# A change to a kernel

A Trainium2 kernel in raw Bass. Each change is traced through the code before it is run; then its result is given, and at the end why.

## The inputs

From the reference program:

~~~python
D_MODEL = 1024
BATCH = 1
SEQ = 256
DEPTH = 1
PLE_DIM = 256
MIX_WIDTH = D_MODEL
GDN_WIDTH = MIX_WIDTH // 2
HGRN_WIDTH = MIX_WIDTH - GDN_WIDTH
HEAD_DIM = 128
GDN_HEADS = GDN_WIDTH // HEAD_DIM
HGRN_HEADS = HGRN_WIDTH // HEAD_DIM
CONV_WIDTH = 4
GDN_CHUNK = 64
HGRN_CHUNK = 16
D_FF = 4 * D_MODEL
EPS = 1e-6
OFF_GDN_QKV = 0
OFF_GDN_Z = OFF_GDN_QKV + 3 * GDN_WIDTH
OFF_GDN_A = OFF_GDN_Z + GDN_WIDTH
OFF_GDN_B = OFF_GDN_A + GDN_HEADS
OFF_HG_F = OFF_GDN_B + GDN_HEADS
OFF_HG_I = OFF_HG_F + HGRN_WIDTH
OFF_HG_Q = OFF_HG_I + HGRN_WIDTH
OFF_HG_G = OFF_HG_Q + HGRN_WIDTH
IN_COLS = OFF_HG_G + HGRN_WIDTH
N_META = 16
D_MIX = D_MODEL
D_SC = D_MIX // 2
D_CF = D_MIX - D_SC
N_GROUPS_SC = 8
N_GROUPS_CF = 8
SC_WIDTH = 3
CF_WIDTH = 31
D_IN = 3 * D_SC + 2 * D_CF
PEER_HEADS = 8
PEER_N_KEYS = 128
PEER_N_EXPERTS = PEER_N_KEYS * PEER_N_KEYS
PEER_D_KEY = 256
PEER_D_HALF = PEER_D_KEY // 2
PEER_TOPK = 16
PEER_CHUNK = 256
_drawn_inputs = setup_inputs
def setup_inputs(seed=0):
    out = dict(first_inputs(seed))
    for name, value in second_inputs(seed + 1).items():
        if name != "x":
            out[name + "_2"] = value
    return out
def setup_inputs(seed=0):
    import zlib
    import numpy as np
    out = dict(_drawn_inputs(seed))
    spreads = {}
    factors = {'gdn_a_log': 3.465,
     'gdn_dt_bias': 7.044,
     'gdn_norm': 3.982,
     'hgrn_norm': 3.323,
     'post_mix_norm': 2.894,
     'pre_mlp_norm': 3.158,
     'post_mlp_norm': 9.367,
     'ple_norm': 17.365,
     'norm_mix_g_2': 3.244,
     'cf_conv_b_2': 10.276,
     'cf_ln_g_2': 26.144,
     'cf_ln_b_2': 25.012,
     'out_norm_g_sc_2': 29.18,
     'out_norm_g_cf_2': 25.795,
     'norm_ffn_g_2': 19.804,
     'final_norm_g_2': 8.018}
    for name, (base, spread) in spreads.items():
        noise = np.random.default_rng([zlib.crc32(name.encode()), seed]).standard_normal(out[name].shape)
        drawn = base * np.exp(spread * noise) if base else spread * noise
        out[name] = __import__('jax').numpy.asarray(drawn.astype(out[name].dtype))
    for name, factor in factors.items():
        out[name] = (out[name] * factor).astype(out[name].dtype)
    return out
~~~

## The kernel

This version passes the check below. Parts that the changes do not touch are left out, as marked.

~~~python
from contextlib import ExitStack
import concourse.bass as bass
from concourse import mybir
F32 = mybir.dt.float32
U32 = mybir.dt.uint32
F32R = mybir.dt.float32r
BF16 = mybir.dt.bfloat16
ALU = mybir.AluOpType
ACT = mybir.ActivationFunctionType
AX_X = mybir.AxisListType.X
P = 128
D = 1024
T = 256
NT = T // P
KD = D // P
HALF = 512
NH = 4
NC = NH * NT
# ... lines 19 to 21 left out
SC_TAPS, CF_TAPS, GDN_TAPS = 3, 31, 4
NHH = 16
TOPK = 16
PEER_H = 8
N_KEYS = 128
LEVELS = 7
# ... lines 28 to 44 left out
G_PLE = G_MLP + MLP_ROUNDS * 16
G_GATE = G_PLE + 2
G_IN2 = G_GATE + 8
G_OUT2 = G_IN2 + 20
G_WQ = G_OUT2 + 8
G_PEER = G_WQ + 16
# ... lines 51 to 61 stand in the diff
COLS = {}
_at = 0
# ... lines 64 to 69 left out
C_IDENT, C_ONES, C_TRI, C_LAST = 0, 128, 256, 384
# ... lines 71 to 77 left out
NCONST = C_EPS + 1
def two_stack_kernel(nc, x_in, pT_in, consts_in, cols_in, rows_in, small_in, wab_in, meta_in,
                     keys_in, stream_in, out):
    ctx = ExitStack()
    with ctx:
        def sb(name, shape, dt=F32):
            return ctx.enter_context(nc.sbuf_tensor(name, shape, dt))
        def sem(name):
            return ctx.enter_context(nc.semaphore(name))
# ... lines 87 to 94 left out
        h = sb("h", [P, NT, D])
        consts = sb("consts", [P, NCONST])
# ... lines 97 to 107 stand in the diff
            n = 1
            for s in shape:
# ... lines 110 to 131 left out
        normed = area(NT, D)
        rows = area(3, D)
        gates = area(NT, 2, HALF)
# ... lines 135 to 144 left out
        attX = area(NH, P)
# ... lines 146 to 150 left out
        ktail = area(NH, P)
        decay = area(NC, P)
        decayT = area(NC, P)
        lmat = area(NC, P)
        xinv = area(NC, P)
        yinv = area(NC, P)
        lvl = area(NC, P)
        tsb = area(NC, P)
        diag = decay
        totals = [fgate.rearrange("p c n -> p (c n)")]
        for l in range(1, LEVELS):
            at = sum(NC * P >> n for n in range(1, l))
# ... lines 163 to 167 left out
        vnew = arena[:, hg:hg + D].rearrange("p (a b) -> p a b", a=2)
# ... lines 169 to 200 left out
        scores = area(NT * NHH, N_KEYS)
        scores2 = area(N_KEYS)
# ... lines 203 to 208 stand in the diff
        cand2 = area(TOPK * TOPK)
# ... lines 210 to 215 left out
        picked = consts[:, C_TRI:C_TRI + NT * 3 * P].rearrange("p (t j n) -> p t j n", t=NT, j=3)
        ident = consts[:, C_IDENT:C_IDENT + P]
# ... lines 218 to 221 left out
        up_square, up_scale = (sb(name, [P, NT])[:, :] for name in ("up_square", "up_scale"))
        eps_col = consts[:, C_EPS:C_EPS + 1]
        osb_rows = osb.rearrange("p t h e -> p t (h e)")
        transposed = [normed, osb_rows, h, h, normed, normed]
        tr_bank = [0, 0, 4, 0, 0, 0]
        normed_at = [0, None, None, None, 4, 8]
        added_at = [None, None, 0, 4]
        OUT_ORDER = (4, 5, 6, 7, 0, 1, 2, 3)
        SSQ_ORDER = [(0, 0), (0, 2)] + [(n, q) for n in range(1, 8) for q in range(4)]
        OUT_ROWS, MLP_ROWS, GATE_ROWS, OUT2_ROWS, V_ROWS = range(5)
# ... lines 232 to 251 left out
        def halves_of(a, s, odd):
            return a.rearrange("p c (n two s) -> p c n two s", two=2, s=s)[:, :, :, odd, :]
        def half_of(a, s, odd):
            return a.rearrange("p (n two s) -> p n two s", two=2, s=s)[:, :, odd, :]
        def packed(a, c, s):
            return a.rearrange("p (c n s) -> p c n s", c=c, s=s)
        def quad(buf, b):
            return buf[:, 4 * b:4 * b + 4, :]
        def bank4(b):
            return bank[b][:, :].rearrange("p (c n) -> p c n", c=4)
        def over(a, n):
            return a.unsqueeze(1).to_broadcast([P, n, a.shape[-1]])
        def spread(a, n):
            return a.unsqueeze(2).to_broadcast([P, a.shape[-1], n])
# ... lines 266 to 291 left out
        rstd = [mstat[:, 84:86], mstat[:, 86:88]]
# ... lines 293 to 309 left out
        rows_quarter, weighted_done, emb_scaled = sem("rows_quarter"), sem("weighted_done"), sem("emb_scaled")
        act_step, dve_step, pool_step = sem("act_step"), sem("dve_step"), sem("pool_step")
        ssq_done = sem("ssq_done")
        rstd_done = sem("rstd_done")
        normed_done = sem("normed_done")
        tr_full = sem("tr_full")
        tr_hi, tr_lo = sem("tr_hi"), sem("tr_lo")
        fq_out = sem("fq_out")
        tap_out = sem("tap_out")
        conv_out = sem("conv_out")
        silu_out = sem("silu_out")
# ... lines 321 to 327 stand in the diff
        gcum_full, gcum_out, gcdiag, last_full, egc_done = (
            sem("gcum_full"), sem("gcum_out"), sem("gcdiag"), sem("last_full"), sem("egc_done"))
        grow_full, dbias, decays = sem("grow_full"), sem("dbias"), sem("decays")
        kk_full, qk_full, qk_out = sem("kk_full"), sem("qk_full"), sem("qk_out")
        vt_full, vt_out, kt_full, kt_out = sem("vt_full"), sem("vt_out"), sem("kt_full"), sem("kt_out")
        lvl_ready, t_full, t_out, d_full, xy_ready = (
            sem("lvl_ready"), sem("t_full"), sem("t_out"), sem("d_full"), sem("xy_ready"))
        r_ready, vn_full, vn_out, st_full, st_out = (
            sem("r_ready"), sem("vn_full"), sem("vn_out"), sem("st_full"), sem("st_out"))
        ks_full, oa_full, qgain_out, q_scaled = sem("ks_full"), sem("oa_full"), sem("qgain_out"), sem("q_scaled")
        head_sq, hr_done, gates_scaled, hgrn_gated, gdn_gated = (
            sem("head_sq"), sem("hr_done"), sem("gates_scaled"), sem("hgrn_gated"), sem("gdn_gated"))
# ... lines 340 to 352 left out
        qT_out, sc_out, gate_in, gate_exp, picked_done = (
            sem("qT_out"), sem("sc_out"), sem("gate_in"), sem("gate_exp"), sem("picked_done"))
        pk_full, pk_out, hot1_ready, hot2_ready, g_full, w_out = (
# ... lines 356 to 361 stand in the diff
        keys_loaded, scores_full = sem("keys_loaded"), sem("scores_full")
# ... lines 363 to 390 left out
        def _(pe):
# ... lines 392 to 404 left out
            def transposes(n):
                src = transposed[n]
                for t in range(NT):
                    for c in range(2):
# ... lines 409 to 415 stand in the diff
                                                     ident)
# ... lines 417 to 582 left out
            pe.wait_ge(att_out, LEVELS + 1)
            pe.wait_ge(kq_ready, LEVELS + 1)
# ... lines 585 to 591 stand in the diff
            pe.wait_ge(silu_out, 8)
            for c in range(NC):
                mm = nc.tensor.matmul(bank[2 + c // 4][:, (c % 4) * P:(c % 4 + 1) * P], conv_c(4, c), conv_c(4, c),
# ... lines 595 to 601 stand in the diff
                                      start=True, stop=True)
# ... lines 603 to 608 left out
            mm.then_inc(vt_full, 1)
# ... lines 610 to 612 left out
            for c in range(NC):
                mm = nc.tensor.transpose(bank[c // 4][:, (c % 4) * P:(c % 4 + 1) * P], lvl[:, c, :], ident)
            mm.then_inc(t0_full, 1)
            pe.wait_ge(lmat_done, 1)
            for hd in range(NH):
                mm = nc.tensor.transpose(bank[2][:, hd * P:(hd + 1) * P], conv_c(4, 2 * hd), ident)
            mm.then_inc(kt_full, 1)
            pe.wait_ge(vt_out, 1)
            for hd in range(NH):
                v = [ivals[:, t, hd * P:(hd + 1) * P] for t in range(NT)]
                o = slice(hd * P, (hd + 1) * P)
                nc.tensor.matmul(bank[6][:, o], attT[:, 2 * hd, :], v[0], start=True, stop=True)
                nc.tensor.matmul(bank[7][:, o], attX[:, hd, :], v[0], start=True, stop=False)
                mm = nc.tensor.matmul(bank[7][:, o], attT[:, 2 * hd + 1, :], v[1], start=False, stop=True)
            mm.then_inc(ob_full, 1)
            pe.wait_ge(kt_out, 1)
            for l in range(1, LEVELS):
                s = 1 << l
                for b in range(2):
                    pe.wait_ge(xy_ready, 2 * (l - 1) + b + 1)
                    pe.wait_ge(lvl_ready, l + 1)
                    for c in range(4):
# ... lines 635 to 665 stand in the diff
                nc.tensor.matmul(bank[b][:, 0:T], zb, zb.unsqueeze(1).to_broadcast([P, NT, P]), start=True, stop=False)
            pe.wait_ge(st_out, 1)
            heads(3, lambda hd: conv_c(4, 2 * hd + 1), hcol(state)).then_inc(ks_full, 1)
# ... lines 669 to 674 left out
            def out_transposes(blocks):
                for t in range(NT):
                    for k in blocks:
                        at = (k % 2) * T + t * P
                        mm = nc.tensor.transpose(bank[4 + k // 2][:, at:at + P], osb_rows[:, t, k * P:(k + 1) * P], ident)
                        if t and k % 2:
                            mm.then_inc(tr_full, 1)
# ... lines 682 to 690 stand in the diff
                    mm.then_inc(oa_full, 1)
# ... lines 692 to 830 left out
            def key_scores(j):
# ... lines 832 to 834 left out
                for t in range(NT):
                    for hh in (2 * j, 2 * j + 1):
                        at = (2 * t + hh % 2) * P
# ... lines 838 to 852 left out
            with pe.Fori(0, ROUTED // PEER_BODY) as i:
                for j in range(PEER_BODY):
                    g = G_PEER + j
# ... lines 856 to 866 stand in the diff
                if e >= PAIRED + 4:
                    pe.wait_ge(late_out, e - PAIRED - 3)
                out_block(w, bank[4 + e % 4][:, 0:T], slice(0, T))
            def gate_group(s):
                half = s % 2
                pe.wait_ge(hot1_ready, s + 1)
                pe.wait_ge(hot2_ready, s + 1)
                if s >= 2:
                    pe.wait_ge(w_out, s - 1)
# ... lines 876 to 891 stand in the diff
            open_sums()
            with pe.Fori(0, N_KEYS // PEER_BODY - 1) as i:
# ... lines 894 to 905 left out
        def _(act):
            steps = [0]
            def link(ins):
                ins.then_inc(act_step, 1)
                steps[0] += 1
                act.wait_ge(act_step, steps[0])
# ... lines 912 to 917 left out
            def quarter(buf, q):
                return buf[:, q // 2, (q % 2) * HALF:(q % 2 + 1) * HALF]
# ... lines 920 to 925 stand in the diff
            def his(g0, n):
                for g in range(g0, g0 + n):
                    hi(g + S)
# ... lines 929 to 935 left out
            def hi(g, round_=0, per=0):
# ... lines 937 to 940 left out
                nc.scalar.activation(w_hi[:, g % S, :], ring[:, g % R, :], ACT.Copy).then_inc(hi_done, 1)
            act.dma_start(consts[:, C_IDENT:C_ONES], consts_in[:, C_IDENT:C_ONES]).then_inc(ident_in, 16)
            act.dma_start(h[:, 0, :], x_in[0, 0:P, :]).then_inc(x_loaded[0], 16)
            act.dma_start(consts[:, C_ONES:C_TRI], consts_in[:, C_ONES:C_TRI]).then_inc(front_in, 16)
# ... lines 945 to 973 left out
            for m in range(12):
# ... lines 975 to 977 left out
                nc.scalar.activation(conv[:, m, :], bank[4 + (G_QKV + m) % 4][:, 0:T], ACT.Copy,
                                     scale=cols[:, w + 3:w + 4]).then_inc(tap_out, 1)
# ... lines 980 to 1027 left out
            def decay_exps(b):
                act.wait_ge(dbias, b + 1)
                for c in range(4 * b, 4 * b + 4):
                    nc.scalar.activation(decay[:, c, :], tsb[:, c, :], ACT.Exp, scale=-1.0, bias=cc(gbeta, c))
# ... lines 1032 to 1039 stand in the diff
            his(G_G + 1, 1)
            act.wait_ge(tiles_done, G_Z + 4)
            for t in range(NT):
                nc.scalar.activation(gates[:, t, 0, :], bank[6 + t][:, :], ACT.Silu).then_inc(z_out, 1)
            his(G_G + 2, 2)
            act.wait_ge(vt_full, 1)
            for b in range(2):
                ins = nc.scalar.activation(quad(vtok, b), bank4(6 + b), ACT.Copy)
            ins.then_inc(vt_out, 1)
            act.wait_ge(tiles_done, G_G + 4)
            for t in range(NT):
                nc.scalar.activation(gates[:, t, 1, :], bank[4 + t][:, :], ACT.Silu).then_inc(g_out, 1)
            act.wait_ge(kt_full, 1)
            act.wait_ge(egc_done, 1)
            for hd in range(NH):
                ins = nc.scalar.activation(ktail[:, hd, :], bank[2][:, hd * P:(hd + 1) * P], ACT.Copy,
                                           scale=cc(tailc, hd))
            ins.then_inc(kt_out, 1)
            for l in range(1, LEVELS):
                for b in range(2):
                    act.wait_ge(t_full, 2 * (l - 1) + b + 1)
                    nc.scalar.activation(quad(tsb, b), bank4(b), ACT.Copy).then_inc(t_out, 1)
                if l <= NT:
                    act.wait_ge(ob_full, 1)
                    nc.scalar.activation(osb[:, l - 1, NH:8, :], bank4(5 + l), ACT.Copy).then_inc(ob_out, 1)
                elif l <= 2 * NT:
                    t = l - NT - 1
                    act.wait_ge(ob_out, t + 1)
# ... lines 1068 to 1071 left out
            def out_blocks(part):
                for j in range(4 * part, 4 * part + 4):
# ... lines 1074 to 1076 left out
                    nc.scalar.activation(hT_hi[:, k, 0:T], bank[4 + k // 2][:, (k % 2) * T:(k % 2 + 1) * T], ACT.Copy,
                                         scale=block_scale(1, k)).then_inc(tr_hi, 1)
# ... lines 1079 to 1135 left out
            gate_sigmoid(0)
            for q in range(1, 4):
# ... lines 1138 to 1144 stand in the diff
                his(G_IN2 + m, 1)
# ... lines 1146 to 1150 left out
                else:
                    act.wait_ge(u_out, b + 1)
                    nc.scalar.activation(cfacc[:, b, :], u_bank[b][:, 0:T], ACT.Identity,
                                         scale=col("cf_conv", b * CF_TAPS), bias=col("cf_b", b)).then_inc(first_tap, 1)
# ... lines 1155 to 1192 left out
            his(G_OUT2 + 3, 1)
# ... lines 1194 to 1200 stand in the diff
                by_token = scores.rearrange("p (t q) n -> p t q n", t=NT)
# ... lines 1202 to 1204 left out
            for m in range(NHH):
                his(G_WQ + m, 1)
                act.wait_ge(tiles_done, G_WQ + m + 1)
                nc.scalar.activation(qT[:, m, :], bank[4 + m % 4][:, 0:T], ACT.Copy).then_inc(qT_out, 1)
# ... lines 1209 to 1220 left out
            gelu_rounds(0, U_EXP // PEER_BODY)
# ... lines 1222 to 1228 stand in the diff
                src = bank[4 + e % 4]
                if gated:
                    ins = nc.scalar.activation(src[:, 0:gated], src[:, 0:gated], ACT.Gelu_apprx_tanh)
                if gated < T:
# ... lines 1233 to 1250 stand in the diff
                gelu_split(e, T)
                if e == TAIL + 2:
                    act.wait_ge(w_out, GROUPS)
                    wgt_high(0, 0)
                    wgt_high(1, 1)
            act.wait_ge(late_out, N_KEYS - PAIRED)
            with act.Fori(0, N_KEYS // PEER_BODY - 1) as i:
                for j in range(PEER_BODY):
                    hi(G_V + j + S, i, PEER_BODY)
                    act.wait_ge(tiles_done, i * PEER_BODY + (G_V + j + 1))
                    nc.scalar.activation(wgt_hi[:, j % 2, :],
                                         act_all[:, bass.ds(i * PEER_BODY + (j + 2), 1), :].rearrange("p a t -> p (a t)"),
                                         ACT.Copy).then_inc(wgt_step, 1)
            act.wait_ge(wgt_out, N_KEYS - PEER_BODY)
# ... lines 1265 to 1281 left out
        def _(pool):
            steps = [0]
            def link(ins):
                ins.then_inc(pool_step, 1)
                steps[0] += 1
                pool.wait_ge(pool_step, steps[0])
# ... lines 1288 to 1337 left out
            def split(g):
# ... lines 1339 to 1341 left out
                nc.gpsimd.tensor_tensor(w_lo[:, g % S, :], ring[:, g % R, :], w_hi[:, g % S, :].bitcast(F32),
                                        ALU.subtract).then_inc(lo_done, 1)
# ... lines 1344 to 1346 left out
            for b in (2, 3):
                for k in range(DVE_TAPS[b], CF_TAPS):
                    ins = nc.gpsimd.tensor_scalar(tap_diag[:, (b - 2) * (CF_TAPS - DVE_TAPS[2]) + k - DVE_TAPS[b], :],
                                                  ident, col("cf_conv", b * CF_TAPS + k), None, ALU.mult)
# ... lines 1351 to 1356 stand in the diff
            def inverse_root(n, r, rms):
# ... lines 1358 to 1363 left out
            split(G_OUT2 + 4)
# ... lines 1365 to 1370 stand in the diff
                pool.wait_ge(tiles_done, round_ * PEER_BODY + (g - S + 1))
                nc.gpsimd.tensor_tensor(w_lo[:, g % S, :], ring[:, g % R, :], w_hi[:, g % S, :].bitcast(F32),
                                        ALU.subtract).then_inc(lo_done, 1)
# ... lines 1374 to 1381 left out
        def _(dve):
            steps = [0]
            def link(ins):
                ins.then_inc(dve_step, 1)
                steps[0] += 1
                dve.wait_ge(dve_step, steps[0])
            def normalise(n):
# ... lines 1389 to 1394 stand in the diff
            def blocks_out(n):
                for k in range(KD):
# ... lines 1397 to 1400 left out
                    nc.vector.scalar_tensor_tensor(hT_lo[:, k, o], src, block_scale(n, k), hT_hi[:, k, o].bitcast(F32),
                                                   ALU.mult, ALU.subtract).then_inc(tr_lo, 1)
            def lo(g, round_=0, per=0):
# ... lines 1404 to 1406 left out
                nc.vector.tensor_tensor(w_lo[:, g % S, :], ring[:, g % R, :], w_hi[:, g % S, :].bitcast(F32),
                                        ALU.subtract).then_inc(lo_done, 1)
# ... lines 1409 to 1431 left out
            for t in range(NT):
                dve.wait_ge(x_loaded[t], 16)
                half = h[:, t, HALF:D]
# ... lines 1435 to 1552 left out
            for b in range(2):
                dve.wait_ge(qgain_out, b + 1)
                nc.vector.tensor_tensor(quad(tsb, b), bank4(2 + b), over(consts[:, C_BIAS:C_BIAS + P], 4), ALU.add)
                nc.vector.tensor_tensor(quad(lvl, b), bank4(2 + b), over(consts[:, C_BIAST:C_BIAST + P], 4),
                                        ALU.subtract).then_inc(dbias, 1)
# ... lines 1558 to 1567 left out
            nc.vector.tensor_tensor(xinv, over(ident, NC), lvl, ALU.subtract).then_inc(x1_done, 1)
# ... lines 1569 to 1574 left out
            dve.wait_ge(t0_full, 1)
# ... lines 1576 to 1582 stand in the diff
            nc.vector.tensor_tensor(rh[:, 0, :, :], vh[:, 0, :, :], spread(bh[:, 0, :], P), ALU.mult).then_inc(r_ready, 1)
            dve.wait_ge(sp_act, 7)
            dve.wait_ge(rqk_done, 1)
# ... lines 1586 to 1593 stand in the diff
            def gdn_rows(t, src):
# ... lines 1595 to 1599 left out
            def out_blocks(part):
                for j in range(4 * part, 4 * part + 4):
# ... lines 1602 to 1604 left out
                    nc.vector.scalar_tensor_tensor(hT_lo[:, k, 0:T], bank[4 + k // 2][:, (k % 2) * T:(k % 2 + 1) * T],
                                                   block_scale(1, k), hT_hi[:, k, 0:T].bitcast(F32),
# ... lines 1607 to 1632 stand in the diff
                o = slice(hd * P, (hd + 1) * P)
# ... lines 1634 to 1636 left out
                    link(ins)
# ... lines 1638 to 1645 stand in the diff
            out_blocks(1)
# ... lines 1647 to 1700 left out
            for t in range(NT):
                for c in range(2):
                    o = slice(c * HALF, (c + 1) * HALF)
                    dve.wait_ge(gsig_out, 2 * t + c + 1)
                    gate = bank[2 * t + c][:, :]
# ... lines 1706 to 1863 left out
            def ranked(n):
                j, t, hh = n // 4, n % 4 // 2, 2 * (n // 4) + n % 2
                dve.wait_ge(sc_out, j + 1)
                at = t * NHH + hh
# ... lines 1868 to 1886 left out
            for t in range(NT):
                for j, (op, arg) in enumerate(((ALU.logical_shift_right, 4), (ALU.bitwise_and, 15))):
# ... lines 1889 to 1892 left out
                    for half in range(2):
                        hs = slice(half * PEER_H // 2, (half + 1) * PEER_H // 2)
                        shape = [P, PEER_H // 2, TOPK, TOPK]
# ... lines 1896 to 1902 left out
            for t in range(NT):
                link(nc.vector.tensor_reduce(gsum[:, t, :], top[:, t, :, :], axis=AX_X, op=ALU.add))
                link(nc.vector.reciprocal(grec[:, t, :], gsum[:, t, :]))
                nc.vector.tensor_tensor(picked[:, t, 2, :].rearrange("p (h k) -> p h k", h=PEER_H), top[:, t, :, :],
                                        spread(grec[:, t, :], TOPK), ALU.mult).then_inc(picked_done, 1)
# ... lines 1908 to 1924 stand in the diff
                nc.vector.tensor_tensor(act_all[:, 0:to, n], act_all[:, 0:to, n], got[:, 0:to, :], ALU.mult)
                nc.vector.tensor_copy(act_all[:, to:, n], got[:, to:, :]).then_inc(w_out, 1)
            def late(e, groups):
                dve.wait_ge(gel_out, 4 + e + 1)
                dve.wait_ge(w_out, groups)
# ... lines 1930 to 1940 stand in the diff
                    .then_inc(wgt_out, 1)
            for e in range(TAIL, N_KEYS):
# ... lines 1943 to 1998 left out
    for at, name in ((G_I, "i"), (G_Z, "z"), (G_G, "g")):
# ... lines 2000 to 2049 left out
~~~

## The check

Each version is built for the chip and then run in the instruction-level simulator with its race detector on. The run must end, and the outputs must be finite and agree with the reference within bounds. A version can fail by a data race, a semaphore race, a deadlock, NaN or inf, wrong values, a read of memory that it has not written, or a refusal by the build. The simulator fills memory that was never written with NaN and refuses most reads of bytes that still belong to an earlier tile.

## Change 1, to the kernel above

~~~diff
--- before.py
+++ after.py
@@ -51,11 +51,13 @@
 G_END = G_PEER + 2 * N_KEYS
 PEER_BODY = 4
 G_V = G_PEER + N_KEYS
-ROUTED = 56
-U_EXP = 44
+ROUTED = 44
+U_EXP = 36
 GROUPS = T // 4
-PAIRED = ROUTED + 2
-TAIL = PAIRED + GROUPS
+PAIRED = ROUTED + 4
+GROUP_TILE = [PAIRED + n + n // 8 for n in range(GROUPS)]
+GROUP_OF = {e: n for n, e in enumerate(GROUP_TILE)}
+TAIL = GROUP_TILE[-1] + 1
 DVE_TAPS = (CF_TAPS, CF_TAPS, 23, 23)
 assert G_MLP % R == 0 and PEER_BODY % R == 0
 assert ROUTED % PEER_BODY == 0 and U_EXP % PEER_BODY == 0 and TAIL <= N_KEYS
@@ -97,11 +99,16 @@
         cols = sb("cols", [P, NCOLS])
         stat = sb("stat", [P, 128])
         idxT = sb("idxT", [P, 3, T])
-        hot1, hot2 = (consts[:, at:at + 1024].rearrange("p (a n e) -> p a n e", a=2, n=4)
-                      for at in (C_TRI, C_TRI + 1024))
+        hot1 = consts[:, C_TRI:C_TRI + 256].bitcast(BF16).rearrange("p (n e) -> p n e", n=4)
+        hot2 = consts[:, C_TRI + 256:C_TRI + 768].bitcast(BF16).rearrange("p (a n e) -> p a n e", a=2, n=4)
+        hotg = consts[:, C_TRI + 768:C_TRI + 2304].bitcast(BF16).rearrange("p (a i n e) -> p a i n e", a=2, i=3, n=4)
+        part16 = consts[:, C_TRI + 256:C_TRI + 384].bitcast(BF16)
+        part_rest = consts[:, C_TRI + 768:C_TRI + 1024]
         wgt_hi = sb("wgt_hi", [P, 2, T], F32R)
         wgt_lo = sb("wgt_lo", [P, 2, T], F32R)
         metaT = sb("metaT", [P, KD, META])
+        def groups_until(e):
+            return sum(1 for at in GROUP_TILE if at <= e)
         bank = [ctx.enter_context(nc.psum_tensor(f"bank{b}", [P, HALF], F32)) for b in range(8)]
         taken = [0]
         def area(*shape):
@@ -203,6 +210,7 @@
         vals = area(NT * NHH, TOPK)
         idx = area(NT * NHH, TOPK)
         idxf = bank[2][:, :].rearrange("p (t h k) -> p t h k", t=NT, h=NHH)
+        gate_parts = bank[2][:, :].rearrange("p (i t) -> p i t", i=2)
         iota_bank, iota16_bank = bank[3][:, 0:P], bank[3][:, P:P + TOPK]
         cand = area(PEER_H, TOPK * TOPK)
         keys = cand.rearrange("p h n -> p (h n)").rearrange("p (q n) -> p q n", q=NHH)
@@ -321,7 +329,7 @@
         z_out, i_out, g_out, ab_out = sem("z_out"), sem("i_out"), sem("g_out"), sem("ab_out")
         abT_full, abT_out, ab_full = sem("abT_full"), sem("abT_out"), sem("ab_full")
         kq_ready, att_full, att_out, tot_done = sem("kq_ready"), sem("att_full"), sem("att_out"), sem("tot_done")
-        attx_full, attx_out, ob_full, ob_out = sem("attx_full"), sem("attx_out"), sem("ob_full"), sem("ob_out")
+        ob_full, ob_out = sem("ob_full"), sem("ob_out")
         sq_done, nsum_full, nsum_out, rqk_done = sem("sq_done"), sem("nsum_full"), sem("nsum_out"), sem("rqk_done")
         lmat_done, x1_done, t0_full = sem("lmat_done"), sem("x1_done"), sem("t0_full")
         sp_act, sp_dve, gdec_done = sem("sp_act"), sem("sp_dve"), sem("gdec_done")
@@ -356,6 +364,7 @@
             sem("pk_full"), sem("pk_out"), sem("hot1_ready"), sem("hot2_ready"), sem("g_full"), sem("w_out"))
         gel_out, wgt_out = sem("gel_out"), sem("wgt_out")
         hot1_eq, late_out = sem("hot1_eq"), sem("late_out")
+        x_full, x_copied = sem("x_full"), sem("x_copied")
         wab_split, pT_high, pT_split = sem("wab_split"), sem("pT_high"), sem("pT_split")
         mid_step, wgt_step = sem("mid_step"), sem("wgt_step")
         yT_high, yT_ready = sem("yT_high"), sem("yT_ready")
@@ -409,7 +418,7 @@
                         if n in (2, 3):
                             pe.wait_ge(added, added_at[n] + 2 * t + c + 1)
                         else:
-                            pe.wait_ge(normed_done, normed_at[n] + 2 * t + c + 1)
+                            pe.wait_ge(normed_done, normed_at[n] + (NT * 2 if t and n else 2 * t + c + 1))
                         for k in range(4 * c, 4 * c + 4):
                             at = (k % 2) * T + t * P
                             mm = nc.tensor.transpose(bank[tr_bank[n] + k // 2][:, at:at + P], src[:, t, k * P:(k + 1) * P],
@@ -585,7 +594,7 @@
             for hd in range(NH):
                 mm = nc.tensor.matmul(bank[0][:, hd * P:(hd + 1) * P], kdec[:, 2 * hd, :], qdec[:, 2 * hd + 1, :],
                                       start=True, stop=True)
-            mm.then_inc(attx_full, 1)
+            mm.then_inc(att_full, 1)
             pe.wait_ge(i_out, 2)
             rows_of(G_G, 0, 4)
             pe.wait_ge(dbias, 2)
@@ -595,7 +604,7 @@
                                       start=True, stop=True)
             mm.then_inc(kk_full, 1)
             rows_of(G_G, 1, 4)
-            pe.wait_ge(attx_out, 1)
+            pe.wait_ge(att_out, LEVELS + 2)
             pe.wait_ge(egc_done, 1)
             for c in range(NC):
                 mm = nc.tensor.matmul(bank[c // 4][:, (c % 4) * P:(c % 4 + 1) * P], conv_c(4, c), conv_c(0, c),
@@ -635,31 +644,40 @@
                         mm = nc.tensor.matmul(bank[b][:, c * P:(c + 1) * P], levels[l % 2][:, 4 * b + c, :],
                                               yinv[:, 4 * b + c, :], start=True, stop=True)
                     mm.then_inc(t_full, 1)
+                    if l > 1:
+                        for c in range(4):
+                            mm = nc.tensor.transpose(bank[2 + b][:, c * P:(c + 1) * P], yinv[:, 4 * b + c, :], ident)
+                        mm.then_inc(x_full, 1)
                 for b in range(2):
                     pe.wait_ge(t_out, 2 * (l - 1) + b + 1)
+                    if l > 1:
+                        pe.wait_ge(x_copied, 2 * (l - 2) + b + 1)
                     for c in range(4):
                         m, o = 4 * b + c, c * P // 2
                         mm = nc.tensor.matmul(bank[2 + b][:, o:o + P // 2], xinv[:, m, :], half_of(tsb[:, m, :], s, 1),
                                               start=True, stop=True)
-                        if l < LEVELS - 1:
-                            mm = nc.tensor.matmul(bank[2 + b][:, T + o:T + o + P // 2], tsb[:, m, :],
-                                                  half_of(xinv[:, m, :], s, 0), start=True, stop=True)
                     mm.then_inc(d_full, 1)
-            pe.wait_ge(xy_ready, 2 * LEVELS)
             pe.wait_ge(ob_out, 2)
             pe.wait_ge(g_out, 2)
             pe.wait_ge(r_ready, 1)
             pe.wait_ge(qk_out, 1)
-            def heads(b, lhs, rhs_of):
-                for hd in range(NH):
+            def heads(b, lhs, rhs_of, some=range(NH)):
+                for hd in some:
                     mm = nc.tensor.matmul(bank[b][:, hd * P:(hd + 1) * P], lhs(hd), rhs_of(hd), start=True, stop=True)
                 return mm
             def hcol(buf):
                 return lambda hd: buf[:, hd * P:(hd + 1) * P]
-            heads(0, lambda hd: yinv[:, 2 * hd, :], hcol(rhs[:, 0, :])).then_inc(vn_full, 1)
-            pe.wait_ge(vn_out, 1)
-            heads(2, lambda hd: ktail[:, hd, :], hcol(vnew[:, 0, :])).then_inc(st_full, 1)
-            heads(1, lambda hd: decayT[:, 2 * hd, :], hcol(vnew[:, 0, :])).then_inc(oa_full, 1)
+            two_heads = (range(0, 2), range(2, 4))
+            for b in range(2):
+                pe.wait_ge(xy_ready, 2 * LEVELS - 1 + b)
+                heads(6 * b, lambda hd: yinv[:, 2 * hd, :], hcol(rhs[:, 0, :]), two_heads[b]).then_inc(vn_full, 1)
+            for b in range(2):
+                pe.wait_ge(vn_out, 1 + b)
+                mm = heads(2, lambda hd: ktail[:, hd, :], hcol(vnew[:, 0, :]), two_heads[b])
+                if b:
+                    mm.then_inc(st_full, 1)
+                mm = heads(1, lambda hd: decayT[:, 2 * hd, :], hcol(vnew[:, 0, :]), two_heads[b])
+            mm.then_inc(oa_full, 1)
             pe.wait_ge(zeroed, 1)
             zb = zeros[:, :].bitcast(BF16)
             for b in (4, 5):
@@ -682,9 +700,11 @@
             pe.wait_ge(hgrn_gated, 8)
             out_transposes(OUT_ORDER[:4])
             pe.wait_ge(r_ready, 2)
-            heads(0, lambda hd: yinv[:, 2 * hd + 1, :], hcol(rhs[:, 1, :])).then_inc(vn_full, 1)
-            pe.wait_ge(vn_out, 2)
+            for b in range(2):
+                heads(3 * b, lambda hd: yinv[:, 2 * hd + 1, :], hcol(rhs[:, 1, :]), two_heads[b]).then_inc(vn_full, 1)
             for hd in range(NH):
+                if hd % 2 == 0:
+                    pe.wait_ge(vn_out, 3 + hd // 2)
                 mm = nc.tensor.matmul(second_rows(hd), decayT[:, 2 * hd + 1, :], vnew[:, 1, hd * P:(hd + 1) * P],
                                       start=False, stop=hd % 2 == 1)
                 if hd % 2:
@@ -856,11 +876,6 @@
                     pe.wait_ge(hi_done, i * PEER_BODY + (g + 1))
                     pe.wait_ge(gel_out, i * PEER_BODY + j + 1)
                     out_block((g % S, i * PEER_BODY + (g + 1)), bank[4 + j][:, 0:T], slice(0, T))
-            pe.wait_ge(picked_done, NT)
-            for j in range(3):
-                for t in range(NT):
-                    mm = nc.tensor.transpose(bank[j // 2][:, (j % 2) * T + t * P:(j % 2) * T + (t + 1) * P], picked[:, t, j, :], ident)
-            mm.then_inc(pk_full, 1)
             def expert_tile(e):
                 w = tile(G_PEER + e)
                 pe.wait_ge(gel_out, e + 1)
@@ -876,16 +891,21 @@
                 else:
                     pe.wait_ge(pk_out, 1)
                 for n in range(4):
-                    mm = nc.tensor.matmul(bank[half][:, n * P:(n + 1) * P], hot2[:, half, n, :],
-                                          hot1[:, half, n, :], start=True, stop=True)
+                    for i in range(3):
+                        mm = nc.tensor.matmul(bank[half][:, n * P:(n + 1) * P], hot2[:, half, n, :],
+                                              hotg[:, half, i, n, :], start=i == 0, stop=i == 2)
                 mm.then_inc(g_full, 1)
-            for e in range(ROUTED, PAIRED):
+            for e in range(ROUTED, PAIRED - 2):
                 expert_tile(e)
-            for s in range(GROUPS):
-                expert_tile(PAIRED + s)
-                gate_group(s)
-            for e in range(TAIL, N_KEYS):
+            pe.wait_ge(picked_done, NT)
+            for j in range(3):
+                for t in range(NT):
+                    mm = nc.tensor.transpose(bank[j // 2][:, (j % 2) * T + t * P:(j % 2) * T + (t + 1) * P], picked[:, t, j, :], ident)
+            mm.then_inc(pk_full, 1)
+            for e in range(PAIRED - 2, N_KEYS):
                 expert_tile(e)
+                if e in GROUP_OF:
+                    gate_group(GROUP_OF[e])
             pe.wait_ge(w_out, GROUPS)
             def wgt_lhs(j, t):
                 return wgt_hi[:, j % 2, t * P:(t + 1) * P], wgt_lo[:, j % 2, t * P:(t + 1) * P]
@@ -920,6 +940,10 @@
             def row_squares(n, stage, q, scale=D ** -0.5):
                 wait_quarter(act, stage, q)
                 squares(n, q, bank[q][:, :], scale=scale)
+            def normalise_last(n):
+                act.wait_ge(rstd_done, 2 * n + NT)
+                nc.scalar.activation(normed[:, 1, HALF:D], h[:, 1, HALF:D], ACT.Copy, scale=rstd[n % 2][:, 1:2])\
+                    .then_inc(normed_done, 1)
             def h_squares(n, updates, q, junk=None):
                 act.wait_ge(added, updates + q + 1)
                 squares(n, q, quarter(h, q), junk)
@@ -1032,8 +1056,8 @@
                     ins = nc.scalar.activation(decayT[:, c, :], lvl[:, c, :], ACT.Exp, bias=cc(nadj, c))
                 ins.then_inc(decays, 1)
             his(G_Z + 3, 1)
-            act.wait_ge(attx_full, 1)
-            nc.scalar.activation(attX.rearrange("p h n -> p (h n)"), bank[0][:, :], ACT.Copy).then_inc(attx_out, 1)
+            act.wait_ge(att_full, LEVELS + 2)
+            nc.scalar.activation(attX.rearrange("p h n -> p (h n)"), bank[0][:, :], ACT.Copy).then_inc(att_out, 1)
             decay_exps(0)
             his(G_G, 1)
             decay_exps(1)
@@ -1138,7 +1162,9 @@
                 gate_sigmoid(q)
                 h_squares(5, 8, q - 1)
             h_squares(5, 8, 3)
-            his(G_GATE + 6, 2)
+            his(G_GATE + 6, 1)
+            normalise_last(5)
+            his(G_GATE + 7, 1)
             blocks_out(4)
             for m in range(8):
                 b = m // 2
@@ -1194,7 +1220,9 @@
             his(G_OUT2 + 4, 2)
             for q in range(4):
                 h_squares(6, 12, q)
-            his(G_OUT2 + 6, 2)
+            his(G_OUT2 + 6, 1)
+            normalise_last(6)
+            his(G_OUT2 + 7, 1)
             blocks_out(5)
             def scores_of(j):
                 act.wait_ge(scores_full, j + 1)
@@ -1222,7 +1250,6 @@
             act.wait_ge(gate_in, 1)
             nc.scalar.activation(top, topx, ACT.Exp).then_inc(gate_exp, 1)
             gelu_rounds(U_EXP // PEER_BODY, ROUTED // PEER_BODY)
-            act.wait_ge(picked_done, NT)
             def gelu_split(e, gated):
                 hi(G_PEER + e + S)
                 act.wait_ge(tiles_done, G_PEER + e + 1)
@@ -1233,18 +1260,20 @@
                     ins = nc.scalar.activation(act_all[:, e, gated:T], src[:, gated:T], ACT.Gelu_apprx_tanh)
                 ins.then_inc(gel_out, 1)
             for e in range(ROUTED, PAIRED):
+                if e == PAIRED - 2:
+                    act.wait_ge(picked_done, NT)
                 gelu_split(e, 0)
             def gate_rows(s):
                 act.wait_ge(hot1_eq, s + 1)
                 for n in range(4):
-                    ins = nc.scalar.activation(hot1[:, s % 2, n, :], hot1[:, s % 2, n, :], ACT.Copy,
+                    ins = nc.scalar.activation(hotg[:, s % 2, 0, n, :], hot1[:, n, :], ACT.Copy,
                                                scale=idxT[:, 2, 4 * s + n:4 * s + n + 1])
                 ins.then_inc(hot1_ready, 1)
             gate_rows(0)
-            for s in range(GROUPS):
-                gelu_split(PAIRED + s, 4 * s + 4)
-                if s + 1 < GROUPS:
-                    gate_rows(s + 1)
+            for e in range(PAIRED, TAIL):
+                gelu_split(e, 4 * groups_until(e))
+                if e in GROUP_OF and GROUP_OF[e] + 1 < GROUPS:
+                    gate_rows(GROUP_OF[e] + 1)
             def wgt_high(j, at):
                 nc.scalar.activation(wgt_hi[:, j % 2, :], act_all[:, at, :], ACT.Copy).then_inc(wgt_step, 1)
             for e in range(TAIL, N_KEYS):
@@ -1351,6 +1380,7 @@
             ins.then_inc(tap_diag_done, 1)
             for n in range(2, 6):
                 inv_rms(n)
+            pool.wait_ge(normed_done, 8)
             split(G_IN2)
             for g in range(G_IN2 + S, G_OUT2 + 1):
                 split(g)
@@ -1365,6 +1395,7 @@
             split(G_OUT2 + 5)
             inverse_root(3, r_cf, rms_cf)
             inv_rms(6)
+            pool.wait_ge(normed_done, 12)
             split(G_WQ)
             def lo_at(g, round_=0):
                 pool.wait_ge(hi_done, round_ * PEER_BODY + (g + 1))
@@ -1389,6 +1420,8 @@
                 for t in range(NT):
                     dve.wait_ge(rstd_done, 2 * n + t + 1)
                     for c in range(2):
+                        if (t, c) == (1, 1) and n > 0:
+                            continue
                         o = slice(c * HALF, (c + 1) * HALF)
                         nc.vector.tensor_scalar(normed[:, t, o], h[:, t, o], rstd[n % 2][:, t:t + 1], None, ALU.mult)\
                             .then_inc(normed_done, 1)
@@ -1576,7 +1609,7 @@
             for b in range(2):
                 nc.vector.tensor_tensor(quad(yinv, b), over(ident, 4), bank4(b), ALU.subtract).then_inc(xy_ready, 1)
             dve.wait_ge(vt_out, 1)
-            dve.wait_ge(attx_full, 1)
+            dve.wait_ge(att_full, LEVELS + 2)
             vh = vtok.rearrange("p (h t) n -> p t h n", t=NT)
             bh = beta.rearrange("p (h t) -> p t h", t=NT)
             rh = rhs.rearrange("p t (h n) -> p t h n", h=NH)
@@ -1586,8 +1619,9 @@
             link(nc.vector.tensor_scalar(negegc, negegc, -1.0, None, ALU.mult))
             link(nc.vector.scalar_tensor_tensor(rqs, rqk[:, 0:8], float(P) ** -0.5, rqk[:, 8:16], ALU.mult, ALU.mult))
             rq = rqs.rearrange("p (h t) -> p t h", t=NT)
-            def hgrn_rows(t):
-                for hd in range(NH):
+            def hgrn_rows(some):
+                for n in some:
+                    t, hd = n // NH, n % NH
                     o = slice(hd * P, (hd + 1) * P)
                     nc.vector.scalar_tensor_tensor(osb[:, t, NH + hd, :], osb[:, t, NH + hd, :], cc(hr, 8 + t * NH + hd),
                                                    gates[:, t, 1, o], ALU.mult, ALU.mult).then_inc(hgrn_gated, 1)
@@ -1607,26 +1641,29 @@
                                                    ALU.mult, ALU.subtract).then_inc(tr_lo, 1)
             for l in range(1, LEVELS):
                 s = 1 << l
-                if l <= NT:
-                    t = l - 1
+                if l == 1:
                     dve.wait_ge(z_out, 2)
-                    g0 = gates[:, t, 0, :].rearrange("p (h n) -> p h n", h=NH)
-                    nc.vector.tensor_tensor(g0, g0, spread(rq[:, t, :], P), ALU.mult).then_inc(gates_scaled, 1)
-                if l == LEVELS - 1:
+                    for t in range(NT):
+                        g0 = gates[:, t, 0, :].rearrange("p (h n) -> p h n", h=NH)
+                        nc.vector.tensor_tensor(g0, g0, spread(rq[:, t, :], P), ALU.mult).then_inc(gates_scaled, 1)
+                if l == LEVELS - 2:
                     dve.wait_ge(hr_done, 1)
                     dve.wait_ge(g_out, 2)
-                    hgrn_rows(0)
-                    hgrn_rows(1)
                 for b in range(2):
                     dve.wait_ge(d_full, 2 * (l - 1) + b + 1)
-                    dy, dx = (packed(bank[2 + b][:, at:at + T], 4, s) for at in (0, T))
-                    y, x = halves_of(quad(yinv, b), s, 1), halves_of(quad(xinv, b), s, 0)
-                    ins = nc.vector.tensor_tensor(y, y, dy, ALU.subtract)
-                    if l < LEVELS - 1:
-                        ins = nc.vector.tensor_tensor(x, x, dx, ALU.subtract)
-                    ins.then_inc(xy_ready, 1)
-            dve.wait_ge(vn_full, 1)
-            nc.vector.tensor_copy(vnew[:, 0, :], bank[0][:, :]).then_inc(vn_out, 1)
+                    y = halves_of(quad(yinv, b), s, 1)
+                    nc.vector.tensor_tensor(y, y, packed(bank[2 + b][:, 0:T], 4, s), ALU.subtract).then_inc(xy_ready, 1)
+                    if l == LEVELS - 2:
+                        hgrn_rows(((0, 1), (2, 3, 4))[b])
+                if l < LEVELS - 1:
+                    for b in range(2):
+                        dve.wait_ge(x_full, 2 * (l - 1) + b + 1)
+                        nc.vector.tensor_copy(quad(xinv, b), bank4(2 + b)).then_inc(x_copied, 1)
+                        if l == LEVELS - 2:
+                            hgrn_rows(((5, 6), (7,))[b])
+            for b in range(2):
+                dve.wait_ge(vn_full, 1 + b)
+                nc.vector.tensor_copy(vnew[:, 0, b * T:(b + 1) * T], bank[6 * b][:, b * T:(b + 1) * T]).then_inc(vn_out, 1)
             dve.wait_ge(ks_full, 1)
             for hd in range(NH):
                 c = 2 * hd + 1
@@ -1638,8 +1675,9 @@
             nc.vector.tensor_tensor(rh[:, 1, :, :], rh[:, 1, :, :], spread(bh[:, 1, :], P), ALU.mult).then_inc(r_ready, 1)
             dve.wait_ge(gates_scaled, NT)
             gdn_rows(0, lambda hd: bank[1][:, hd * P:(hd + 1) * P])
-            dve.wait_ge(vn_full, 2)
-            nc.vector.tensor_copy(vnew[:, 1, :], bank[0][:, :]).then_inc(vn_out, 1)
+            for b in range(2):
+                dve.wait_ge(vn_full, 3 + b)
+                nc.vector.tensor_copy(vnew[:, 1, b * T:(b + 1) * T], bank[3 * b][:, b * T:(b + 1) * T]).then_inc(vn_out, 1)
             out_blocks(0)
             gdn_rows(1, lambda hd: bank[4 + hd // 2][:, (hd % 2) * P:(hd % 2 + 1) * P])
             los(G_OUT, 2)
@@ -1908,17 +1946,30 @@
             dve.wait_ge(pk_full, 1)
             for j in range(3):
                 link(nc.vector.tensor_copy(idxT[:, j, :], bank[j // 2][:, (j % 2) * T:(j % 2 + 1) * T]))
+            gate = idxT[:, 2, :]
+            link(nc.vector.tensor_copy(part16, gate))
+            link(nc.vector.tensor_tensor(part_rest, gate, part16, ALU.subtract))
+            link(nc.vector.tensor_copy(gate, part16))
+            link(nc.vector.tensor_copy(part16, part_rest))
+            link(nc.vector.tensor_copy(gate_parts[:, 0, :], part16))
+            link(nc.vector.tensor_tensor(gate_parts[:, 1, :], part_rest, part16, ALU.subtract))
             dve.sem_inc(pk_out, 1)
             def hot_rows(s):
                 half, tok = s % 2, slice(4 * s, 4 * s + 4)
                 if s >= 2:
                     dve.wait_ge(g_full, s - 1)
-                nc.vector.tensor_tensor(hot1[:, half, :, :], over(iota_bank, 4), spread(idxT[:, 0, tok], P), ALU.is_equal)\
+                if s:
+                    dve.wait_ge(hot1_ready, s)
+                    dve.wait_ge(hot2_ready, s)
+                nc.vector.tensor_tensor(hot1, over(iota_bank, 4), spread(idxT[:, 0, tok], P), ALU.is_equal)\
                     .then_inc(hot1_eq, 1)
-                nc.vector.tensor_tensor(hot2[:, half, :, :], over(iota_bank, 4), spread(idxT[:, 1, tok], P), ALU.is_equal)\
-                    .then_inc(hot2_ready, 1)
+                nc.vector.tensor_tensor(hot2[:, half, :, :], over(iota_bank, 4), spread(idxT[:, 1, tok], P), ALU.is_equal)
+                dve.wait_ge(hot1_eq, s + 1)
+                shape = [P, 2, 4, P]
+                nc.vector.tensor_tensor(hotg[:, half, 1:3, :, :], gate_parts[:, :, tok].unsqueeze(3).to_broadcast(shape),
+                                        hot1.unsqueeze(1).to_broadcast(shape), ALU.mult).then_inc(hot2_ready, 1)
             def gated(s):
-                to, n = PAIRED + s, slice(4 * s, 4 * s + 4)
+                to, n = GROUP_TILE[s], slice(4 * s, 4 * s + 4)
                 got = bank[s % 2][:, :].rearrange("p (n e) -> p e n", n=4)
                 dve.wait_ge(g_full, s + 1)
                 dve.wait_ge(gel_out, 4 + to)
@@ -1930,11 +1981,12 @@
                 nc.vector.tensor_tensor(act_all[:, e, 0:4 * groups], act_all[:, e, 0:4 * groups],
                                         bank[4 + e % 4][:, 0:4 * groups], ALU.mult).then_inc(late_out, 1)
             hot_rows(0)
-            for s in range(GROUPS):
-                if s + 1 < GROUPS:
-                    hot_rows(s + 1)
-                gated(s)
-                late(PAIRED + s, s + 1)
+            for e in range(PAIRED, TAIL):
+                if e in GROUP_OF:
+                    if GROUP_OF[e] + 1 < GROUPS:
+                        hot_rows(GROUP_OF[e] + 1)
+                    gated(GROUP_OF[e])
+                late(e, groups_until(e))
             def wgt_low(j, at, n):
                 dve.wait_ge(wgt_step, n + 1)
                 nc.vector.tensor_tensor(wgt_lo[:, j % 2, :], at, wgt_hi[:, j % 2, :].bitcast(F32), ALU.subtract)\
~~~

### Trace

1. Hunks in order.
 - Constants: ROUTED 44, U_EXP 36, PAIRED 48, GROUP_TILE, TAIL.
 - bf16 views hot1, hot2, hotg, part16 and the fp32 view part_rest over consts; gate_parts in bank 2.
 - attx_full and attx_out folded into att_full and att_out; new x_full, x_copied.
 - PE transposes(n): new normed_done thresholds.
 - PE inverse levels: x by transposing yinv through banks 2 and 3; vn in halves over banks 0, 6 and then 0, 3.
 - PE experts: pk transposes moved; three bf16 matmuls per gate group.
 - ACT: normalise_last(5) and (6), the att rename, gate_rows into hotg, gelu schedule.
 - Pool: two normed_done waits.
 - DVE: normalise skips (1,1) for n > 0; hgrn_rows split; x copies; gate splitting; hot_rows, gated, late.

2. Constants. GROUP_TILE runs 48+0+0=48, 55 for n=7, 57 for n=8, and 48+63+7=118 at the end. TAIL=119, at most 128, and 44 and 36 divide by 4, so the asserts hold. TAIL+2=121 is still inside the tail loop.

3. Views. hot1 is 256 fp32 columns, 512 bf16 = 4·128. hot2 is 512 columns, 1024 = 2·4·128. hotg is 1536 columns, 3072 = 2·3·4·128. part16 is 128 columns, 256 bf16 = T. Shapes fit. hotg ends at column 2560; the old pair ended at 2304. The owner of 2304..2560 is on left-out lines, so nothing is concluded there.

4. Does part16 or hot1 destroy `picked` while it is read? picked covers C_TRI..C_TRI+768. DVE writes there only after `dve.wait_ge(pk_full, 1)`, which the last PE transpose increments; the Trainium skill states that matmuls complete in program order. part_rest aliases hotg, but its last reader is a linked DVE instruction before pk_out and hot_rows(0), and ACT writes hotg only after hot1_eq. Closed.

5. Gate values. gate becomes its bf16 part, the remainder is split again, and the third part is rounded to bf16 in hotg. Three parts keep about 24 bits, and each product with a 0/1 row is exact until that last rounding. Accumulation uses start at i==0 and stop at i==2 in fp32 PSUM, one 128-column range at a time, groups never interleaved. The hotg multiply has one PSUM input (gate_parts) and one SBUF input, which is legal.

6. Group buffers. For s=0 there is no wait; for s=1 hot1_ready≥1 and hot2_ready≥1 cover both readers of the single hot1; for s=2 g_full≥1 frees half 0. gate_rows(2) waits hot1_eq≥3, incremented after that g_full wait, so ACT's hotg write follows it. The hot2 write has no increment of its own, but the next DVE instruction's hot2_ready follows it on a strict FIFO queue.

7. Late tiles. Tile 48 has one group, so gated(0) waits gel_out≥52 (tiles through 47 done) and late(48) waits w_out≥1. Tile 56 has no group: groups_until is 8, so columns 32.. get raw gelu, and group 8 at tile 57 multiplies them after gel_out≥61. Tile 118: 64 groups, 256 columns, and the zero-width `gated < T` branch is skipped. PE tile 52 waits late_out≥1, the reader of its bank. No wait cycle: hot_rows(s+1) needs g_full s and ACT's earlier gate_rows(s).

8. Do tiles 44 and 45 overwrite scratch before picked_done? The old code wrote tiles 44..55 at this same stage, after gate_exp, so the addresses are ones already free there. Tile 46 waits picked_done.

9. Inverse levels. At l=2 PE waits xy_ready 3 and 4, transposes yinv, and raises x_full 1 and 2. DVE's l=1 trip copies on 1 and 2; PE's d matmuls wait x_copied 1 and 2. At l=6 x_full is 9, 10, matched by DVE's l=5. DVE overwrites xinv only after both d_full of the old level. Final xy_ready is 2+12=14, matching 13 and 14. x = yᵀ agrees with the initial I−lvl pair.

10. Value halves. Bank 6 is freed by ob_out≥2, bank 3 by r_ready≥2, bank 0 by vn_out. Quad 0 holds heads 0 and 1, so xy_ready 13 is enough for the first half. hgrn_gated counts 2+3+2+1=8. hr_done is now awaited at level 5; its producer is left out.

11. att counts: PE waits att_out LEVELS+1 before the matmul now raising att_full, so ACT's extra increment is behind that wait, if earlier att_full totals LEVELS+1, which is on left-out lines.

12. normed_done. DVE's normalise(5) increments for (0,0), (0,1), (1,0); ACT's `normalise_last` does `.then_inc(normed_done, 1)` for (1,1). Before it the count is 4. PE transposes(4) wait 5 for (0,0), 6 for (0,1), and 8 for both t=1 halves. The t=1 wait is sound, since it needs all four.

13. Can ACT's increment meet the wait at 5 or 6? ACT waits only `rstd_done, 2 * n + NT` = 12. DVE's first write waits rstd_done≥11, so it may start no later in permission than ACT, but ACT waits for nothing that DVE's (0,0) or (0,1) raises. Suppose rstd_done is 12 while DVE is still busy: ACT writes its quarter, count 5, and PE transposes normed[:,0,0:512] unwritten by DVE. Likewise 6 can be (0,0) plus ACT's.

14. Does another line order them? `h_squares(5, 8, 3)` waits for DVE's additions, which precede normalise. `his(G_GATE + 6, 1)` prepares a weight tile. The Pool wait `normed_done, 8` follows inv_rms(5), so it cannot hold rstd_done back. The likely timing favours DVE, since the last squares and Pool's root come before 12, but timing is no ordering. The same shape recurs at n=6 with 9 and 10.

15. Weighing. The inverse, value and gate changes close on their counts; the unprinted owner of consts 2304..2560 and of hr_done stay open. The printed fault is one semaphore incremented by two unordered engines with intermediate waits at 5 and 6. A detector that asks which increments can meet a wait should report it, even if values come out right in the simulated order. The forecast is a semaphore race, with some chance that the detector accepts the observed order.

Verdict before the run: it fails with a semaphore race (chance of passing: 41 in 100).

### Result

The version failed with a semaphore race.

~~~text
SemaphoreRace: Activation (I-8377) increments semaphore 130:normed_done from 7 to 8 and is not ordered after PE (I-2728)'s wait for it >= 5, which can be met by DVE (I-11333) (incremented it to 5) and also by this update: on hardware the wait may pass after either.
~~~

## Trying a fix

Steps 12 to 14 found this fault. I-8377 is ACT's `normalise_last`, and I-2728 is PE's wait at 5. Repair: ACT waits for DVE's three increments, at 7 for n=5 and 11 for n=6, placing its increment after those counted by the waits at 5, 6, 9, 10.

~~~diff
--- before.py
+++ after.py
@@ -943,4 +943,5 @@
             def normalise_last(n):
                 act.wait_ge(rstd_done, 2 * n + NT)
+                act.wait_ge(normed_done, normed_at[n - 1] + 2 * NT - 1)
                 nc.scalar.activation(normed[:, 1, HALF:D], h[:, 1, HALF:D], ACT.Copy, scale=rstd[n % 2][:, 1:2])\
                     .then_inc(normed_done, 1)
~~~

`normed_at[4]` and `normed_at[5]` give thresholds 7 and 11, reached by DVE alone, so ACT's quarter always makes 8 or 12. The new risk is a cycle through weight tiles that ACT prepares after `normalise_last`. At n=5 the observed 7 to 8 shows DVE finishing first without them; n=6 is likely alike. Faults later in the changed expert part may still be hidden. Chance of passing: 77 in 100.

The patched version passed the check.

The run confirms that both waits can be met, at n=6 too, where the try guessed at left-out lines; the patched version was not run on a chip. The patch cures the fault but gives up the overlap of ACT's quarter with DVE's three, an order that the data does not need. "reached by DVE alone" is false for 11: that count includes ACT's own increment at n=5, which made 8.

## Why change 1 failed

A count names the part that is written only if no unordered increment can stand in for one that the wait counts. An increment which the wait did not count is safe when ordered after the wait, or after the increments that it counted; the message reports an update with neither order. Before the change DVE alone made all four increments in order, which protected these waits. On a chip PE could read old bytes if ACT ran ahead; the Trainium skill's overview says the engines run in parallel and synchronise only through semaphores (not run).

The trace in hindsight. The forecast was right, by the right cause. Steps 12 and 13 decided it. The message names only the case at n=5; the patched version orders n=6 by the same line, and no run tested that case alone.

Step 7 is false in "group 8 at tile 57 multiplies them": `slice(4 * s, 4 * s + 4)` gives group 8 only columns 32 to 35; later groups take the rest. Step 1's "three bf16 matmuls per gate group" is also false: `gate_group` issues three for each of four tokens, so twelve.

Step 11 and the doubts on the consts columns and `hr_done` rested on left-out lines; step 6 leaned on FIFO order for hot2. The patched version leaves all of these as they were and passed, so the check found no fault in them.

To carry over. When part of a producer's work moves to another engine that raises the same semaphore, test every intermediate wait: if the new engine's increment can meet it before the old one's, the count no longer says which part is written.
